# A change to a kernel

A Trainium2 kernel in Tile. Each change is traced through the code before it is run; then its result is given, and at the end why.

## The reference

~~~python
import math
import jax, jax.numpy as jnp
from jax import lax
import numpy as np
D_MODEL = 2048
BATCH = 1
SEQ = 256
DEPTH = 2
N_A_LAYERS = DEPTH // 2
N_B_LAYERS = DEPTH - N_A_LAYERS
RMS_EPS = 1e-6
E_A = D_MODEL
POOL_WINDOWS = (2, 4, 8, 16)
N_POOL_GROUPS = len(POOL_WINDOWS)
POOL_GROUP_DIM = E_A // N_POOL_GROUPS
HEAD_DIM = 128
HEADS_PER_GROUP = D_MODEL // HEAD_DIM
DILATED_PAIRS = ((128, 1), (512, 4), (2048, 16))
N_DIL_GROUPS = len(DILATED_PAIRS)
E_B = HEADS_PER_GROUP * HEAD_DIM
ROPE_THETA = 10000.0
NEG_INF = -1e30
kernel_name = "yoco_pool_dilated_hybrid"
def rmsnorm(x, g):
    xf = x.astype(jnp.float32)
    inv = lax.rsqrt(jnp.mean(xf * xf, axis=-1, keepdims=True) + RMS_EPS)
    return (xf * inv).astype(x.dtype) * g
def rope_tables(seq):
    inv_freq = 1.0 / (ROPE_THETA ** (jnp.arange(0, HEAD_DIM, 2, dtype=jnp.float32) / HEAD_DIM))
    ang = jnp.arange(seq, dtype=jnp.float32)[:, None] * inv_freq[None, :]
    return jnp.cos(ang), jnp.sin(ang)
def apply_rope(t, cos, sin):
    tf = t.astype(jnp.float32)
    t1, t2 = tf[..., : HEAD_DIM // 2], tf[..., HEAD_DIM // 2:]
    c, s = cos[None, :, None, :], sin[None, :, None, :]
    return jnp.concatenate([t1 * c - t2 * s, t2 * c + t1 * s], axis=-1).astype(t.dtype)
def multiscale_causal_pool(u):
    b, s, _ = u.shape
    u4 = u.reshape(b, s, N_POOL_GROUPS, POOL_GROUP_DIM)
    csum = jnp.cumsum(u4.astype(jnp.float32), axis=1)
    csum = jnp.concatenate([jnp.zeros_like(csum[:, :1]), csum], axis=1)
    win = jnp.asarray(POOL_WINDOWS, dtype=jnp.int32)
    t1 = jnp.arange(1, s + 1, dtype=jnp.int32)[:, None]
    lower = jnp.maximum(t1 - win[None, :], 0)
    c_lo = csum[:, lower, jnp.arange(N_POOL_GROUPS)[None, :], :]
    count = jnp.minimum(t1, win[None, :]).astype(jnp.float32)
    mean = (csum[:, 1:] - c_lo) / count[None, :, :, None]
    return (mean - u4.astype(jnp.float32)).astype(u.dtype)
def dilated_window_attention(q, k, v, window, dilation):
    b, s, h, hd = q.shape
    d = dilation
    nb = window // dilation
    m = s // d
    nblk = -(-m // nb)
    m_pad = nblk * nb
    def residues(t):
        return t.reshape(b, m, d, h, hd).transpose(0, 2, 3, 1, 4)
    qr, kr, vr = residues(q), residues(k), residues(v)
    qb = jnp.pad(qr, ((0, 0), (0, 0), (0, 0), (0, m_pad - m), (0, 0))).reshape(b, d, h, nblk, nb, hd)
    kv_pad = ((0, 0), (0, 0), (0, 0), (nb, m_pad - m), (0, 0))
    kp = jnp.pad(kr, kv_pad).reshape(b, d, h, nblk + 1, nb, hd)
    vp = jnp.pad(vr, kv_pad).reshape(b, d, h, nblk + 1, nb, hd)
    kb = jnp.concatenate([kp[:, :, :, :-1], kp[:, :, :, 1:]], axis=4)
    vb = jnp.concatenate([vp[:, :, :, :-1], vp[:, :, :, 1:]], axis=4)
    scores = jnp.einsum('bdhnqc,bdhnkc->bdhnqk', qb, kb).astype(jnp.float32) * (1.0 / math.sqrt(hd))
    r_idx = jnp.arange(nb)[:, None]
    c_idx = jnp.arange(2 * nb)[None, :]
    band = (c_idx >= r_idx) & (c_idx <= r_idx + nb)
    blk = jnp.arange(nblk)[:, None, None]
    mask = band[None] & (blk * nb + c_idx[None] >= nb)
    scores = jnp.where(mask[None, None, None], scores, NEG_INF)
    lse = jax.nn.logsumexp(scores, axis=-1)
    p = jnp.exp(scores - lse[..., None]).astype(v.dtype)
    out = jnp.einsum('bdhnqk,bdhnkc->bdhnqc', p, vb)
    out = out.reshape(b, d, h, m_pad, hd)[:, :, :, :m]
    lse = lse.reshape(b, d, h, m_pad)[:, :, :, :m]
    out = out.transpose(0, 3, 1, 2, 4).reshape(b, s, h, hd)
    lse = lse.transpose(0, 3, 1, 2).reshape(b, s, h)
    return out, lse
def setup_inputs(seed: int = 0) -> dict:
    key = jax.random.key(seed)
    ks = jax.random.split(key, 13)
    f32 = jnp.float32
    x = jax.random.normal(ks[0], (BATCH, SEQ, D_MODEL), f32)
    norm_a = 1.0 + 0.1 * jax.random.normal(ks[1], (N_A_LAYERS, D_MODEL), f32)
    w_in_a = jax.random.normal(ks[2], (N_A_LAYERS, D_MODEL, 2 * E_A), f32) * D_MODEL ** -0.5
    w_grp_a = jax.random.normal(ks[3], (N_A_LAYERS, N_POOL_GROUPS, POOL_GROUP_DIM, POOL_GROUP_DIM), f32) * POOL_GROUP_DIM ** -0.5
    scale_a = 1.0 + 0.1 * jax.random.normal(ks[4], (N_A_LAYERS, E_A), f32)
    w_out_a = jax.random.normal(ks[5], (N_A_LAYERS, E_A, D_MODEL), f32) * E_A ** -0.5
    norm_kv = 1.0 + 0.1 * jax.random.normal(ks[6], (D_MODEL,), f32)
    w_k = jax.random.normal(ks[7], (D_MODEL, E_B), f32) * D_MODEL ** -0.5
    w_v = jax.random.normal(ks[8], (D_MODEL, E_B), f32) * D_MODEL ** -0.5
    norm_b = 1.0 + 0.1 * jax.random.normal(ks[9], (N_B_LAYERS, D_MODEL), f32)
    w_in_b = jax.random.normal(ks[10], (N_B_LAYERS, D_MODEL, N_DIL_GROUPS * E_B + E_B), f32) * D_MODEL ** -0.5
    w_out_b = jax.random.normal(ks[11], (N_B_LAYERS, E_B, D_MODEL), f32) * E_B ** -0.5
    norm_f = 1.0 + 0.1 * jax.random.normal(ks[12], (D_MODEL,), f32)
    return {"x": x, "norm_a": norm_a, "w_in_a": w_in_a, "w_grp_a": w_grp_a, "scale_a": scale_a,
            "w_out_a": w_out_a, "norm_kv": norm_kv, "w_k": w_k, "w_v": w_v, "norm_b": norm_b,
            "w_in_b": w_in_b, "w_out_b": w_out_b, "norm_f": norm_f}
def reference(x, norm_a, w_in_a, w_grp_a, scale_a, w_out_a, norm_kv, w_k, w_v, norm_b, w_in_b, w_out_b, norm_f):
    b, s, _ = x.shape
    cos, sin = rope_tables(s)
    k_shared = None
    v_shared = None
    for layer in range(DEPTH):
        if layer < N_A_LAYERS:
            i = layer
            hdn = rmsnorm(x, norm_a[i])
            proj = hdn @ w_in_a[i]
            u, gate = proj[..., :E_A], proj[..., E_A:]
            pooled = multiscale_causal_pool(u)
            y = jnp.einsum('bsgc,gcd->bsgd', pooled, w_grp_a[i]).reshape(b, s, E_A) * scale_a[i]
            x = x + (y * jax.nn.silu(gate)) @ w_out_a[i]
            if layer == N_A_LAYERS - 1:
                kv_in = rmsnorm(x, norm_kv)
                k_shared = apply_rope((kv_in @ w_k).reshape(b, s, HEADS_PER_GROUP, HEAD_DIM), cos, sin)
                v_shared = (kv_in @ w_v).reshape(b, s, HEADS_PER_GROUP, HEAD_DIM)
        else:
            i = layer - N_A_LAYERS
            hdn = rmsnorm(x, norm_b[i])
            proj = hdn @ w_in_b[i]
            q_all = proj[..., : N_DIL_GROUPS * E_B].reshape(b, s, N_DIL_GROUPS, HEADS_PER_GROUP, HEAD_DIM)
            gate = proj[..., N_DIL_GROUPS * E_B:]
            outs = []
            lses = []
            for g, (window, dilation) in enumerate(DILATED_PAIRS):
                q = apply_rope(q_all[:, :, g], cos, sin)
                o_g, lse_g = dilated_window_attention(q, k_shared, v_shared, window, dilation)
                outs.append(o_g)
                lses.append(lse_g)
            alpha = jax.nn.softmax(jnp.stack(lses, axis=0), axis=0)
            merged = jnp.sum(alpha[..., None].astype(x.dtype) * jnp.stack(outs, axis=0), axis=0)
            merged = merged.reshape(b, s, E_B)
            x = x + (merged * jax.nn.silu(gate)) @ w_out_b[i]
    return rmsnorm(x, norm_f)
_drawn_inputs = setup_inputs
def setup_inputs(seed=0):
    import zlib
    import numpy as np
    out = dict(_drawn_inputs(seed))
    spreads = {}
    factors = {'norm_kv': 3.938, 'norm_b': 3.834}
    for name, (base, spread) in spreads.items():
        noise = np.random.default_rng([zlib.crc32(name.encode()), seed]).standard_normal(out[name].shape)
        drawn = base * np.exp(spread * noise) if base else spread * noise
        out[name] = __import__('jax').numpy.asarray(drawn.astype(out[name].dtype))
    for name, factor in factors.items():
        out[name] = (out[name] * factor).astype(out[name].dtype)
    return out
~~~

## The kernel

This version passes the check below.

~~~python
import math
from contextlib import ExitStack
import numpy as np
import concourse.bass as bass
import concourse.tile as tile
from concourse import mybir
from concourse._compat import with_exitstack
F32 = mybir.dt.float32
F32R = mybir.dt.float32r
AF = mybir.ActivationFunctionType
ALU = mybir.AluOpType
P = 128
D = 2048
S = 256
KT = D // P
NH = 16
HD = 128
WINDOWS = (2, 4, 8, 16)
DILATED = ((128, 1), (512, 4), (2048, 16))
THETA = 10000.0
EPS = 1e-6
CW = 1024
SPLIT_AHEAD = 3
SPLIT_BUFS = 4
RAW_BUFS = 4
SLOTS = 54
def _units(w, cols):
    k = w.shape[0] // P
    t = w[:, cols].reshape(k, P, -1, P).transpose(2, 1, 0, 3)
    n = t.shape[0]
    return t.reshape(n, P, k * P // CW, CW).transpose(0, 2, 1, 3).reshape(-1, P, CW)
def _wide(w, cols):
    k = w.shape[0] // P
    t = w[:, cols].reshape(k // 2, 2, P, 512).transpose(0, 2, 1, 3)
    return t.reshape(-1, P, CW)
def _pack_weights(w_in_a, w_grp_a, w_out_a, w_k, w_v, w_in_b, w_out_b):
    parts = []
    for g in range(4):
        u = slice(512 * g, 512 * g + 512)
        parts.append(_wide(w_in_a, u) if g == 0 else _units(w_in_a, u))
        parts.append(_units(w_in_a, slice(D + 512 * g, D + 512 * g + 512)))
        parts.append(_wide(w_grp_a[g], slice(0, 512)))
    parts.append(_units(w_out_a, slice(0, D)))
    parts.append(_units(w_k, slice(0, D)))
    for j in range(4):
        parts.append(_wide(w_v, slice(512 * j, 512 * j + 512)))
    parts.append(_units(w_in_b, slice(3 * D, 4 * D)))
    for h in range(NH):
        for g in range(3):
            at = g * D + h * HD
            parts.append(_units(w_in_b, slice(at, at + HD)))
    first = _units(w_out_b, slice(0, 3 * P))
    parts.append(first[0::2])
    parts.append(first[1::2])
    parts.append(_units(w_out_b, slice(3 * P, D)))
    return np.ascontiguousarray(np.concatenate(parts, 0))
def _consts():
    half = HD // 2
    inv_freq = (1.0 / (THETA ** (np.arange(0, HD, 2, dtype=np.float32) / np.float32(HD)))).astype(np.float32)
    ang = inv_freq[:, None] * np.arange(S, dtype=np.float32)[None, :]
    cos, sin = np.cos(ang).astype(np.float32), np.sin(ang).astype(np.float32)
    c = np.concatenate([cos, cos], 0)
    s = np.concatenate([-sin, sin], 0)
    q = np.arange(S)[:, None]
    k = np.arange(S)[None, :]
    masks = []
    for window, dil in DILATED:
        ok = (k <= q) & ((q - k) % dil == 0) & (q - k <= window)
        masks.append(np.where(ok, 0.0, -1e30).astype(np.float32))
    m0 = np.concatenate([m[:P, :P] for m in masks], 1)
    m1 = np.concatenate([m[P:, :] for m in masks], 1)
    late = np.ascontiguousarray(np.concatenate([c, s, m0, m1], 1))
    rc = np.concatenate([1.0 / np.minimum(np.arange(1, 17), w) for w in WINDOWS]).astype(np.float32)
    early = np.ascontiguousarray(
        np.concatenate([np.eye(P, dtype=np.float32), np.broadcast_to(rc, (P, 64))], 1)
    )
    return early, late
@with_exitstack
def build(ctx: ExitStack, tc, w, xT, vecs, early, late, outT):
    nc = tc.nc
    V, A, G, T, SY = nc.vector, nc.scalar, nc.gpsimd, nc.tensor, nc.sync
    n_chunks = w.shape[0]
    const = ctx.enter_context(tc.tile_pool(name="const", bufs=1))
    acts = ctx.enter_context(tc.tile_pool(name="acts", bufs=1))
    wp = ctx.enter_context(tc.tile_pool(name="wp", bufs=1))
    work = ctx.enter_context(tc.tile_pool(name="work", bufs=2))
    ps = ctx.enter_context(tc.tile_pool(name="ps", bufs=1, space=bass.MemoryType.PSUM))
    raw, hi, lo = {}, {}, {}
    state = {"dma": 0, "split": 0}
    def load_to(c):
        while state["dma"] < min(c, n_chunks):
            i = state["dma"]
            raw[i] = wp.tile([P, CW], F32, tag="raw", name=f"raw{i}", bufs=RAW_BUFS)
            SY.dma_start(raw[i], w[i])
            state["dma"] += 1
    def split_to(c):
        while state["split"] < min(c, n_chunks):
            i = state["split"]
            load_to(i + 1)
            hi[i] = wp.tile([P, CW], F32R, tag="hi", name=f"hi{i}", bufs=SPLIT_BUFS)
            lo[i] = wp.tile([P, CW], F32R, tag="lo", name=f"lo{i}", bufs=SPLIT_BUFS)
            A.activation(hi[i], raw[i], AF.Copy)
            V.tensor_tensor(lo[i], raw[i], hi[i].bitcast(F32), ALU.subtract)
            del raw[i]
            state["split"] += 1
            load_to(i + 1 + RAW_BUFS)
    def need(c):
        split_to(c + 1 + SPLIT_AHEAD)
    vec = const.tile([P, 5 * KT], F32, name="vec")
    SY.dma_start(vec, vecs)
    g_a, s_a, g_kv, g_b, g_f = (vec[:, i * KT:(i + 1) * KT] for i in range(5))
    x = []
    for k in range(KT):
        xk = acts.tile([P, S], F32, tag="x", name=f"x{k}", bufs=KT)
        x.append(xk)
    def load_x(k):
        SY.dma_start(x[k], xT[k * P:(k + 1) * P, :])
    early_t = const.tile([P, 192], F32, name="early_t")
    late_t = const.tile([P, 512 + 3 * P + 3 * S], F32, name="late_t")
    ident = early_t[:, :P]
    cosT, sinT = late_t[:, :S], late_t[:, S:2 * S]
    mask0 = late_t[:, 512:512 + 3 * P]
    mask1 = late_t[:, 512 + 3 * P:]
    ones = const.tile([P, P], F32, name="ones")
    G.memset(ones, 1.0)
    for k in range(4):
        load_x(k)
        load_to(k // 2 + 1)
    def slot(dtype, name):
        return acts.tile([P, S], dtype, tag="s", name=name, bufs=SLOTS)
    def unit_bank(name):
        return ps.tile([P, 512], F32, tag="unit", name=name, bufs=3)
    def mm3(out, wh, wl, xs, first, last):
        xh, xl = xs
        T.matmul(out, wh, xh, start=first, stop=False)
        T.matmul(out, wh, xl, start=False, stop=False)
        T.matmul(out, wl, xh, start=False, stop=last)
    def chunk_mm(bank, c, xs, k0, ks, last_k=KT - 1):
        for k in ks:
            at = (k - k0) * P
            mm3(bank[:, :S], hi[c][:, at:at + P], lo[c][:, at:at + P], xs[k], k == 0, k == last_k)
    pos = {"c": 0}
    def unit(name, xs):
        bank = unit_bank(name)
        for j in range(2):
            c = pos["c"]
            need(c)
            chunk_mm(bank, c, xs, 8 * j, range(8 * j, 8 * j + 8))
            pos["c"] += 1
        return bank
    def split_x(tag, k, src, scale=None):
        if tag == "xs":
            t = acts.tile([P, 2 * S], F32R, tag=tag, name=f"{tag}{k}_{state['split']}", bufs=KT + 2)
            h, l = t[:, :S], t[:, S:]
        else:
            h, l = slot(F32R, f"{tag}h{k}"), slot(F32R, f"{tag}l{k}")
        if scale is None:
            A.activation(h, src, AF.Copy)
            V.tensor_tensor(l, src, h.bitcast(F32), ALU.subtract)
        else:
            A.activation(h, src, AF.Copy, scale=scale)
            V.scalar_tensor_tensor(l, src, scale, h.bitcast(F32), ALU.mult, ALU.subtract)
        return h, l
    def add_square(acc, src, first):
        sq = work.tile([P, S], F32, tag="sq", name="sq")
        if first:
            A.activation(acc, src, AF.Square)
        else:
            A.activation(sq, src, AF.Square)
            G.tensor_tensor(acc, acc, sq, ALU.add)
    def rms_columns(acc, name):
        b = ps.tile([P, 512], F32, tag="tp", name=f"col_{name}", bufs=1)
        for t in range(2):
            T.matmul(b[:, t:t + 1], acc[:, t * P:(t + 1) * P], ones[:, :1], start=True, stop=True)
        ms = const.tile([P, 2], F32, name=f"ms_{name}")
        V.tensor_scalar(ms, b[:, :2], 1.0 / D, EPS, ALU.mult, ALU.add)
        y = const.tile([P, 2], F32, name=f"y_{name}")
        tmp = const.tile([P, 2], F32, name=f"tmp_{name}")
        A.activation(tmp, ms, AF.Sqrt)
        V.reciprocal(y, tmp)
        V.tensor_tensor(tmp, y, y, ALU.mult)
        V.tensor_tensor(tmp, tmp, ms, ALU.mult)
        V.tensor_scalar(tmp, tmp, -0.5, 1.5, ALU.mult, ALU.add)
        V.tensor_tensor(y, y, tmp, ALU.mult)
        dg = work.tile([P, 2, P], F32, tag="dg", name=f"dg_{name}", bufs=1)
        for t in range(2):
            V.tensor_scalar(dg[:, t, :], ident, y[:, t:t + 1], None, ALU.mult)
        return y, dg
    def rms_broadcast(dg, name):
        b = ps.tile([P, 512], F32, tag="tp", name=f"bc_{name}", bufs=1)
        for t in range(2):
            T.matmul(b[:, t * P:(t + 1) * P], ones, dg[:, t, :], start=True, stop=True)
        return b[:, :S]
    acc_a = const.tile([P, S], F32, name="acc_a")
    xs = []
    first_banks = [ps.tile([P, 512], F32, tag=t, name=f"ub{i}", bufs=b)
                   for i, (t, b) in enumerate((("unit", 3), ("unit", 3), ("unit", 3), ("av", 1)))]
    for k in range(KT):
        xs.append(split_x("xs", k, x[k], g_a[:, k:k + 1]))
        add_square(acc_a, x[k], k == 0)
        if k % 2 == 0:
            need_c = k // 2
            split_to(need_c + 1)
        c = k // 2
        for n in range(4):
            at = (k % 2) * 512 + n * P
            mm3(first_banks[n][:, :S], hi[c][:, at:at + P], lo[c][:, at:at + P], xs[k], k == 0, k == KT - 1)
        if k + 4 < KT:
            load_x(k + 4)
            load_to((k + 4) // 2 + 1)
        if k == 8:
            SY.dma_start(early_t, early)
    pos["c"] = 8
    need(8)
    y_a, dg_a = rms_columns(acc_a, "a")
    inv_a = const.tile([P, S], F32, name="inv_a")
    ps_inv_a = rms_broadcast(dg_a, "a")
    V.tensor_copy(inv_a, ps_inv_a)
    pads = []
    for j in range(3):
        t = const.tile([P, 16 + S], F32, name=f"pad{j}")
        G.memset(t[:, :16], 0.0)
        pads.append(t)
    def pool_unit(bank, g, n):
        win = WINDOWS[g]
        V.tensor_tensor(pads[0][:, 16:], bank[:, :S], inv_a, ALU.mult)
        cur, step, at = pads[0], 1, 1
        while step < win:
            nxt = pads[at]
            V.tensor_tensor(nxt[:, 16:], cur[:, 16:], cur[:, 16 - step:16 + S - step], ALU.add)
            cur, at, step = nxt, 3 - at, step * 2
        u = pads[0][:, 16:]
        d = work.tile([P, S], F32, tag="pd", name="pd")
        V.scalar_tensor_tensor(d, cur[:, 16:], 1.0 / win, u, ALU.mult, ALU.subtract)
        V.tensor_tensor(d[:, :win], cur[:, 16:16 + win], early_t[:, P + 16 * g:P + 16 * g + win], ALU.mult)
        V.tensor_tensor(d[:, :win], d[:, :win], u[:, :win], ALU.subtract)
        return split_x("pl", f"{g}_{n}", d)
    zs = []
    for g in range(4):
        pooled, gates = [], []
        for n in range(4):
            bank = first_banks[n] if g == 0 else unit(f"u{g}_{n}", xs)
            pooled.append(pool_unit(bank, g, n))
        for n in range(4):
            bank = unit(f"ga{g}_{n}", xs)
            sg = slot(F32, f"sga{g}_{n}")
            V.tensor_tensor(sg, bank[:, :S], inv_a, ALU.mult)
            A.activation(sg, sg, AF.Silu)
            gates.append(sg)
        c = pos["c"]
        need(c)
        need(c + 1)
        for n in range(4):
            bank = unit_bank(f"y{g}_{n}")
            for k in range(4):
                at = (k % 2) * 512 + n * P
                cc = c + k // 2
                mm3(bank[:, :S], hi[cc][:, at:at + P], lo[cc][:, at:at + P], pooled[k], k == 0, k == 3)
            kz = 4 * g + n
            z = work.tile([P, S], F32, tag="zf", name="zf")
            V.scalar_tensor_tensor(z, bank[:, :S], s_a[:, kz:kz + 1], gates[n], ALU.mult, ALU.mult)
            zs.append(split_x("zs", kz, z))
        pos["c"] += 2
        if g == 0:
            SY.dma_start(late_t, late)
    acc_1 = const.tile([P, S], F32, name="acc_1")
    xkv = []
    for n in range(KT):
        bank = unit(f"xa{n}", zs)
        V.tensor_tensor(x[n], bank[:, :S], x[n], ALU.add)
        xkv.append(split_x("xs", n, x[n], g_kv[:, n:n + 1]))
        add_square(acc_1, x[n], n == 0)
    ci = const.tile([P, S], F32, name="ci")
    si = const.tile([P, S], F32, name="si")
    def rope(bank, out):
        sw = work.tile([P, S], F32, tag="sw", name="sw")
        A.activation(sw[:64], bank[64:, :S], AF.Copy)
        A.activation(sw[64:], bank[:64, :S], AF.Copy)
        V.tensor_tensor(out, bank[:, :S], ci, ALU.mult)
        V.tensor_tensor(sw, sw, si, ALU.mult)
        V.tensor_tensor(out, out, sw, ALU.add)
    kT = []
    banks = []
    inv_1 = const.tile([P, S], F32, name="inv_1")
    for h in range(NH):
        banks.append(unit(f"k{h}", xkv))
        if h == 0:
            y_1, dg_1 = rms_columns(acc_1, "1")
            continue
        if h == 1:
            b = rms_broadcast(dg_1, "1")
            V.tensor_tensor(ci, b, cosT, ALU.mult)
            V.tensor_tensor(si, b, sinT, ALU.mult)
            A.activation(inv_1, b, AF.Copy)
        while banks:
            t = slot(F32, f"kT{len(kT)}")
            rope(banks.pop(0), t)
            kT.append(t)
    vt = [[], []]
    xb = []
    for j in range(4):
        b2 = [unit_bank(f"v{j}_{t}") for t in range(2)]
        for k in range(KT):
            c = pos["c"] + k // 2
            if k % 2 == 0:
                need(c)
            wh = hi[c][:, (k % 2) * 512:(k % 2) * 512 + 512]
            wl = lo[c][:, (k % 2) * 512:(k % 2) * 512 + 512]
            for t in range(2):
                xh, xl = (part[:, t * P:(t + 1) * P] for part in xkv[k])
                T.matmul(b2[t], xh, wh, start=k == 0, stop=False)
                T.matmul(b2[t], xh, wl, start=False, stop=False)
                T.matmul(b2[t], xl, wh, start=False, stop=k == KT - 1)
            if j == 3:
                xb.append(split_x("xs", k, x[k], g_b[:, k:k + 1]))
        pos["c"] += 8
        for t in range(2):
            for half in range(2):
                v = slot(F32, f"vt{j}_{t}_{half}")
                A.activation(v, b2[t][:, half * S:half * S + S], AF.Copy, scale=y_1[:, t:t + 1])
                vt[t].append(v)
    gates = []
    for h in range(NH):
        bank = unit(f"gb{h}", xb)
        sg = slot(F32, f"sgb{h}")
        V.tensor_tensor(sg, bank[:, :S], inv_1, ALU.mult)
        A.activation(sg, sg, AF.Silu)
        gates.append(sg)
    q, sc, pm, pt, zb = {}, {}, {}, {}, {}
    qscale = 1.0 / math.sqrt(HD)
    def scores(h, g):
        if g == 0:
            sc[h] = (ps.tile([P, 512], F32, tag="sc0", name=f"sc0_{h}", bufs=1),
                     ps.tile([P, 1024], F32, tag="sc1", name=f"sc1_{h}", bufs=1))
        a, b = sc[h]
        T.matmul(a[:, g * P:(g + 1) * P], q[h, g][:, :P], kT[h][:, :P], start=True, stop=True)
        T.matmul(b[:, g * S:(g + 1) * S], q[h, g][:, P:], kT[h], start=True, stop=True)
    def softmax(h):
        out = []
        for t, (b, mask, n) in enumerate(((sc[h][0], mask0, P), (sc[h][1], mask1, S))):
            e = work.tile([P, 3, n], F32, tag=f"e{t}", name="e")
            nm = work.tile([P, 1], F32, tag="nm", name="nm", bufs=4)
            sm = work.tile([P, 1], F32, tag="sm", name="sm", bufs=4)
            r = work.tile([P, 1], F32, tag="r", name="r", bufs=4)
            V.tensor_tensor_reduce(e, b[:, :3 * n].rearrange("p (g k) -> p g k", g=3),
                                   mask.rearrange("p (g k) -> p g k", g=3),
                                   -qscale, 3e38, ALU.add, ALU.min, accum_out=nm)
            A.activation(e, e, AF.Exp, bias=nm, scale=-1.0, accum_out=sm)
            V.reciprocal(r, sm)
            p = e[:, 0]
            V.tensor_tensor(p, p, e[:, 1], ALU.add)
            V.tensor_tensor(p, p, e[:, 2], ALU.add)
            V.tensor_scalar(p, p, r, None, ALU.mult)
            out.append(p)
        pm[h] = out
    def transposes(h):
        b = ps.tile([P, 512], F32, tag="tp", name=f"pt{h}", bufs=1)
        p0, p1 = pm.pop(h)
        T.transpose(b[:, :P], p0, ident)
        T.transpose(b[:, P:2 * P], p1[:, :P], ident)
        T.transpose(b[:, 2 * P:3 * P], p1[:, P:], ident)
        pt[h] = work.tile([P, 3 * P], F32, tag="pt", name="pt")
        A.activation(pt[h], b[:, :3 * P], AF.Copy)
    def values(h):
        b = ps.tile([P, 512], F32, tag="av", name=f"av{h}", bufs=1)
        at = slice((h % 2) * P, (h % 2) * P + P)
        p = pt.pop(h)
        T.matmul(b[:, :S], vt[0][h // 2][:, at], p[:, :S], start=True, stop=False)
        T.matmul(b[:, P:S], vt[1][h // 2][:, at], p[:, S:], start=False, stop=True)
        z = work.tile([P, S], F32, tag="zf", name="zf")
        V.tensor_tensor(z, b[:, :S], gates[h], ALU.mult)
        zb[h] = split_x("zs", h, z)
    def after(u):
        if u >= 1 and u - 1 < 3 * NH:
            scores((u - 1) // 3, (u - 1) % 3)
            if (u - 1) % 3 == 2:
                softmax((u - 1) // 3)
        if u % 3 == 2 and u // 3 >= 1:
            transposes(u // 3 - 1)
        if u % 3 == 0 and u // 3 >= 2:
            values(u // 3 - 2)
    for u in range(3 * NH):
        h, g = divmod(u, 3)
        bank = unit(f"q{h}_{g}", xb)
        q[h, g] = work.tile([P, S], F32, tag="q", name="q", bufs=4)
        rope(bank, q[h, g])
        after(u)
    acc_2 = const.tile([P, S], F32, name="acc_2")
    def residual(n, bank):
        V.tensor_tensor(x[n], bank[:, :S], x[n], ALU.add)
        add_square(acc_2, x[n], n == 0)
    b3 = [unit_bank(f"xb{n}") for n in range(3)]
    c0 = pos["c"]
    for n in range(3):
        need(c0 + n)
        chunk_mm(b3[n], c0 + n, zb, 0, range(8))
        after(3 * NH + n)
    for n in range(3):
        need(c0 + 3 + n)
        chunk_mm(b3[n], c0 + 3 + n, zb, 8, range(8, 14))
        if n == 1:
            values(NH - 1)
    for n in range(3):
        chunk_mm(b3[n], c0 + 3 + n, zb, 8, range(14, 16))
        residual(n, b3[n])
    pos["c"] += 6
    for n in range(3, KT):
        residual(n, unit(f"xb{n}", zb))
    y_2, dg_2 = rms_columns(acc_2, "2")
    b = rms_broadcast(dg_2, "2")
    for n in range(KT):
        V.scalar_tensor_tensor(x[n], x[n], g_f[:, n:n + 1], b, ALU.mult, ALU.mult)
        SY.dma_start(outT[n * P:(n + 1) * P, :], x[n])
def kernel(x, norm_a, w_in_a, w_grp_a, scale_a, w_out_a, norm_kv, w_k, w_v, norm_b, w_in_b, w_out_b, norm_f):
    import concourse.bacc as bacc
    from concourse.bass_utils import run_bass_kernel_spmd
    w = _pack_weights(w_in_a[0], w_grp_a[0], w_out_a[0], w_k, w_v, w_in_b[0], w_out_b[0])
    xT = np.ascontiguousarray(x[0].T)
    vecs = np.ascontiguousarray(np.concatenate(
        [v.reshape(KT, P).T for v in (norm_a[0], scale_a[0], norm_kv, norm_b[0], norm_f)], 1))
    early, late = _consts()
    arrays = {"w_dram": w, "xT_dram": xT, "vecs_dram": vecs, "early_dram": early, "late_dram": late}
    nc = bacc.Bacc("TRN2", target_bir_lowering=False, num_devices=1)
    args = [nc.dram_tensor(n, a.shape, mybir.dt.from_np(a.dtype), kind="ExternalInput").ap()
            for n, a in arrays.items()]
    out = nc.dram_tensor("out_dram", (D, S), F32, kind="ExternalOutput").ap()
    with tile.TileContext(nc) as tc:
        build(tc, *args, out)
    r = run_bass_kernel_spmd(nc, [arrays], core_ids=[0])
    return np.ascontiguousarray(r.results[0]["out_dram"].T).reshape(1, S, D)
~~~

## The check

Each version is built for the chip and then run in the instruction-level simulator with its race detector on. The run must end, and the outputs must be finite and agree with the reference within bounds. A version can fail by a data race, a semaphore race, a deadlock, NaN or inf, wrong values, a read of memory that it has not written, or a refusal by the build. The simulator fills memory that was never written with NaN and refuses most reads of bytes that still belong to an earlier tile. Tile gives a tile its slot at its first write; tiles of one tag take their slots in the order in which the code first writes them, while other ready work may be reordered; a deadlock over slots is found when the kernel is built.

## Change 1, to the kernel above

~~~diff
--- before.py
+++ after.py
@@ -23,7 +23,7 @@
 SPLIT_AHEAD = 3
 SPLIT_BUFS = 4
 RAW_BUFS = 4
-SLOTS = 54
+SLOTS = 33
 def _units(w, cols):
     k = w.shape[0] // P
     t = w[:, cols].reshape(k, P, -1, P).transpose(2, 1, 0, 3)
@@ -86,12 +86,18 @@
     work = ctx.enter_context(tc.tile_pool(name="work", bufs=2))
     ps = ctx.enter_context(tc.tile_pool(name="ps", bufs=1, space=bass.MemoryType.PSUM))
     raw, hi, lo = {}, {}, {}
-    state = {"dma": 0, "split": 0}
+    state = {"dma": 0, "split": 0, "use": 0}
+    half = CW // 2
     def load_to(c):
         while state["dma"] < min(c, n_chunks):
             i = state["dma"]
             raw[i] = wp.tile([P, CW], F32, tag="raw", name=f"raw{i}", bufs=RAW_BUFS)
-            SY.dma_start(raw[i], w[i])
+            if i == 0:
+                SY.dma_start(raw[i][:, :half], w[i][:, :half])
+                load_x(0)
+                SY.dma_start(raw[i][:, half:], w[i][:, half:])
+            else:
+                SY.dma_start(raw[i], w[i])
             state["dma"] += 1
     def split_to(c):
         while state["split"] < min(c, n_chunks):
@@ -99,79 +105,86 @@
             load_to(i + 1)
             hi[i] = wp.tile([P, CW], F32R, tag="hi", name=f"hi{i}", bufs=SPLIT_BUFS)
             lo[i] = wp.tile([P, CW], F32R, tag="lo", name=f"lo{i}", bufs=SPLIT_BUFS)
-            A.activation(hi[i], raw[i], AF.Copy)
-            V.tensor_tensor(lo[i], raw[i], hi[i].bitcast(F32), ALU.subtract)
+            for at in (slice(0, half), slice(half, CW)) if i == 0 else (slice(0, CW),):
+                A.activation(hi[i][:, at], raw[i][:, at], AF.Copy)
+                V.tensor_tensor(lo[i][:, at], raw[i][:, at], hi[i][:, at].bitcast(F32), ALU.subtract)
             del raw[i]
             state["split"] += 1
-            load_to(i + 1 + RAW_BUFS)
     def need(c):
         split_to(c + 1 + SPLIT_AHEAD)
+        load_to(c + 1 + SPLIT_AHEAD + RAW_BUFS)
     vec = const.tile([P, 5 * KT], F32, name="vec")
-    SY.dma_start(vec, vecs)
+    A.dma_start(vec, vecs)
     g_a, s_a, g_kv, g_b, g_f = (vec[:, i * KT:(i + 1) * KT] for i in range(5))
-    x = []
-    for k in range(KT):
-        xk = acts.tile([P, S], F32, tag="x", name=f"x{k}", bufs=KT)
-        x.append(xk)
+    x_all = acts.tile([P, KT, S], F32, name="x_all")
+    x = [x_all[:, k, :] for k in range(KT)]
     def load_x(k):
         SY.dma_start(x[k], xT[k * P:(k + 1) * P, :])
     early_t = const.tile([P, 192], F32, name="early_t")
     late_t = const.tile([P, 512 + 3 * P + 3 * S], F32, name="late_t")
     ident = early_t[:, :P]
-    cosT, sinT = late_t[:, :S], late_t[:, S:2 * S]
+    ci, si = late_t[:, :S], late_t[:, S:2 * S]
     mask0 = late_t[:, 512:512 + 3 * P]
     mask1 = late_t[:, 512 + 3 * P:]
     ones = const.tile([P, P], F32, name="ones")
     G.memset(ones, 1.0)
-    for k in range(4):
-        load_x(k)
-        load_to(k // 2 + 1)
-    def slot(dtype, name):
-        return acts.tile([P, S], dtype, tag="s", name=name, bufs=SLOTS)
-    def unit_bank(name):
-        return ps.tile([P, 512], F32, tag="unit", name=name, bufs=3)
-    def mm3(out, wh, wl, xs, first, last):
-        xh, xl = xs
-        T.matmul(out, wh, xh, start=first, stop=False)
-        T.matmul(out, wh, xl, start=False, stop=False)
-        T.matmul(out, wl, xh, start=False, stop=last)
-    def chunk_mm(bank, c, xs, k0, ks, last_k=KT - 1):
+    acc = const.tile([P, S], F32, name="acc")
+    inv = const.tile([P, S], F32, name="inv")
+    load_to(1)
+    load_x(1)
+    load_to(2)
+    load_x(2)
+    load_x(3)
+    def slot(shape, dtype, name):
+        return acts.tile([P, *shape], dtype, tag="s", name=name, bufs=SLOTS)
+    def bank_of(name, tag="unit"):
+        return ps.tile([P, 2, S], F32, tag=tag, name=name, bufs=3 if tag == "unit" else 1)
+    def mm_h(bank, wh, xk, first):
+        T.matmul(bank, wh, xk, start=first, stop=False)
+    def mm_l(bank, wl, xk, last):
+        T.matmul(bank[:, 1], wl, xk[:, 0], start=False, stop=last)
+    def chunk_mm(bank, c, xs, k0, ks):
         for k in ks:
             at = (k - k0) * P
-            mm3(bank[:, :S], hi[c][:, at:at + P], lo[c][:, at:at + P], xs[k], k == 0, k == last_k)
-    pos = {"c": 0}
+            mm_h(bank, hi[c][:, at:at + P], xs[k], k == 0)
+            mm_l(bank, lo[c][:, at:at + P], xs[k], k == KT - 1)
     def unit(name, xs):
-        bank = unit_bank(name)
+        bank = bank_of(name)
         for j in range(2):
-            c = pos["c"]
+            c = state["use"]
             need(c)
             chunk_mm(bank, c, xs, 8 * j, range(8 * j, 8 * j + 8))
-            pos["c"] += 1
+            state["use"] += 1
         return bank
-    def split_x(tag, k, src, scale=None):
-        if tag == "xs":
-            t = acts.tile([P, 2 * S], F32R, tag=tag, name=f"{tag}{k}_{state['split']}", bufs=KT + 2)
-            h, l = t[:, :S], t[:, S:]
-        else:
-            h, l = slot(F32R, f"{tag}h{k}"), slot(F32R, f"{tag}l{k}")
+    def total(bank):
+        t = work.tile([P, S], F32, tag="tot", name="tot", bufs=3)
+        A.activation(t, bank[:, 1], AF.Copy)
+        V.tensor_tensor(t, bank[:, 0], t, ALU.add)
+        return t
+    def split_x(t, src, scale=None):
+        h, l = t[:, 0], t[:, 1]
         if scale is None:
             A.activation(h, src, AF.Copy)
             V.tensor_tensor(l, src, h.bitcast(F32), ALU.subtract)
         else:
             A.activation(h, src, AF.Copy, scale=scale)
             V.scalar_tensor_tensor(l, src, scale, h.bitcast(F32), ALU.mult, ALU.subtract)
-        return h, l
-    def add_square(acc, src, first):
-        sq = work.tile([P, S], F32, tag="sq", name="sq")
+        return t
+    def xs_tile(name):
+        return acts.tile([P, 2, S], F32R, tag="xs", name=name, bufs=KT + 1)
+    def add_square(src, first):
         if first:
             A.activation(acc, src, AF.Square)
         else:
+            sq = work.tile([P, S], F32, tag="sq", name="sq")
             A.activation(sq, src, AF.Square)
             G.tensor_tensor(acc, acc, sq, ALU.add)
-    def rms_columns(acc, name):
-        b = ps.tile([P, 512], F32, tag="tp", name=f"col_{name}", bufs=1)
+    def rms_columns(name, parts):
+        b = bank_of(f"col_{name}", "tp")[:, 0]
         for t in range(2):
-            T.matmul(b[:, t:t + 1], acc[:, t * P:(t + 1) * P], ones[:, :1], start=True, stop=True)
+            for i, part in enumerate(parts):
+                T.matmul(b[:, t:t + 1], part[:, t * P:(t + 1) * P], ones[:, :1],
+                         start=i == 0, stop=i == len(parts) - 1)
         ms = const.tile([P, 2], F32, name=f"ms_{name}")
         V.tensor_scalar(ms, b[:, :2], 1.0 / D, EPS, ALU.mult, ALU.add)
         y = const.tile([P, 2], F32, name=f"y_{name}")
@@ -187,159 +200,190 @@
             V.tensor_scalar(dg[:, t, :], ident, y[:, t:t + 1], None, ALU.mult)
         return y, dg
     def rms_broadcast(dg, name):
-        b = ps.tile([P, 512], F32, tag="tp", name=f"bc_{name}", bufs=1)
+        b = bank_of(f"bc_{name}", "tp")[:, 0]
         for t in range(2):
             T.matmul(b[:, t * P:(t + 1) * P], ones, dg[:, t, :], start=True, stop=True)
-        return b[:, :S]
-    acc_a = const.tile([P, S], F32, name="acc_a")
-    xs = []
-    first_banks = [ps.tile([P, 512], F32, tag=t, name=f"ub{i}", bufs=b)
-                   for i, (t, b) in enumerate((("unit", 3), ("unit", 3), ("unit", 3), ("av", 1)))]
-    for k in range(KT):
-        xs.append(split_x("xs", k, x[k], g_a[:, k:k + 1]))
-        add_square(acc_a, x[k], k == 0)
-        if k % 2 == 0:
-            need_c = k // 2
-            split_to(need_c + 1)
-        c = k // 2
-        for n in range(4):
-            at = (k % 2) * 512 + n * P
-            mm3(first_banks[n][:, :S], hi[c][:, at:at + P], lo[c][:, at:at + P], xs[k], k == 0, k == KT - 1)
-        if k + 4 < KT:
-            load_x(k + 4)
-            load_to((k + 4) // 2 + 1)
-        if k == 8:
-            SY.dma_start(early_t, early)
-    pos["c"] = 8
-    need(8)
-    y_a, dg_a = rms_columns(acc_a, "a")
-    inv_a = const.tile([P, S], F32, name="inv_a")
-    ps_inv_a = rms_broadcast(dg_a, "a")
-    V.tensor_copy(inv_a, ps_inv_a)
+        return b
     pads = []
     for j in range(3):
-        t = const.tile([P, 16 + S], F32, name=f"pad{j}")
+        t = slot([16 + S], F32, f"pad{j}")
         G.memset(t[:, :16], 0.0)
         pads.append(t)
     def pool_unit(bank, g, n):
         win = WINDOWS[g]
-        V.tensor_tensor(pads[0][:, 16:], bank[:, :S], inv_a, ALU.mult)
+        V.tensor_tensor(pads[0][:, 16:], total(bank), inv, ALU.mult)
         cur, step, at = pads[0], 1, 1
         while step < win:
             nxt = pads[at]
             V.tensor_tensor(nxt[:, 16:], cur[:, 16:], cur[:, 16 - step:16 + S - step], ALU.add)
             cur, at, step = nxt, 3 - at, step * 2
         u = pads[0][:, 16:]
-        d = work.tile([P, S], F32, tag="pd", name="pd")
+        d = work.tile([P, S], F32, tag="zf", name="pd")
         V.scalar_tensor_tensor(d, cur[:, 16:], 1.0 / win, u, ALU.mult, ALU.subtract)
         V.tensor_tensor(d[:, :win], cur[:, 16:16 + win], early_t[:, P + 16 * g:P + 16 * g + win], ALU.mult)
         V.tensor_tensor(d[:, :win], d[:, :win], u[:, :win], ALU.subtract)
-        return split_x("pl", f"{g}_{n}", d)
-    zs = []
-    for g in range(4):
-        pooled, gates = [], []
+        return split_x(slot([2, S], F32R, f"pool{g}_{n}"), d)
+    def gate_unit(bank, out):
+        V.tensor_tensor(out, total(bank), inv, ALU.mult)
+        A.activation(out, out, AF.Silu)
+    xs = []
+    sc1 = ps.tile([P, 4, S], F32, tag="sc1", name="first", bufs=1)
+    first = [bank_of("first_av", "av"), bank_of("first_sc0", "sc0"), sc1[:, :2], sc1[:, 2:]]
+    for k in range(KT):
+        c = k // 2
+        if k == 0:
+            split_to(1)
+        xs.append(split_x(xs_tile(f"xs{k}"), x[k], g_a[:, k:k + 1]))
+        if k % 2 == 0:
+            split_to(c + 2)
+            load_to(c + 4)
+        add_square(x[k], k == 0)
+        at = (k % 2) * 512
         for n in range(4):
-            bank = first_banks[n] if g == 0 else unit(f"u{g}_{n}", xs)
-            pooled.append(pool_unit(bank, g, n))
+            mm_h(first[n], hi[c][:, at + n * P:at + n * P + P], xs[k], k == 0)
         for n in range(4):
-            bank = unit(f"ga{g}_{n}", xs)
-            sg = slot(F32, f"sga{g}_{n}")
-            V.tensor_tensor(sg, bank[:, :S], inv_a, ALU.mult)
-            A.activation(sg, sg, AF.Silu)
-            gates.append(sg)
-        c = pos["c"]
+            mm_l(first[n], lo[c][:, at + n * P:at + n * P + P], xs[k], k == KT - 1)
+        if k + 4 < KT:
+            load_x(k + 4)
+        if k == 10:
+            SY.dma_start(early_t, early)
+    state["use"] = 8
+    pooled, gates, zs = {}, {}, []
+    def u_units(g):
+        for n in range(4):
+            pooled[g, n] = pool_unit(unit(f"u{g}_{n}", xs), g, n)
+    def gate_tile(g, n):
+        pair = slot([2, S], F32, f"sga{g}_{n}") if n % 2 == 0 else gates[g, n - 1][0]
+        gates[g, n] = pair, pair[:, n % 2]
+        return pair[:, n % 2]
+    def group_units(g):
+        c = state["use"]
         need(c)
         need(c + 1)
         for n in range(4):
-            bank = unit_bank(f"y{g}_{n}")
+            bank = bank_of(f"y{g}_{n}")
             for k in range(4):
                 at = (k % 2) * 512 + n * P
                 cc = c + k // 2
-                mm3(bank[:, :S], hi[cc][:, at:at + P], lo[cc][:, at:at + P], pooled[k], k == 0, k == 3)
+                mm_h(bank, hi[cc][:, at:at + P], pooled[g, k], k == 0)
+                mm_l(bank, lo[cc][:, at:at + P], pooled[g, k], k == 3)
             kz = 4 * g + n
             z = work.tile([P, S], F32, tag="zf", name="zf")
-            V.scalar_tensor_tensor(z, bank[:, :S], s_a[:, kz:kz + 1], gates[n], ALU.mult, ALU.mult)
-            zs.append(split_x("zs", kz, z))
-        pos["c"] += 2
-        if g == 0:
-            SY.dma_start(late_t, late)
-    acc_1 = const.tile([P, S], F32, name="acc_1")
+            V.scalar_tensor_tensor(z, total(bank), s_a[:, kz:kz + 1], gates[g, n][1], ALU.mult, ALU.mult)
+            zs.append(split_x(slot([2, S], F32R, f"zs{kz}"), z))
+        state["use"] += 2
+    banks = []
+    for n in range(3):
+        banks.append(unit(f"ga0_{n}", xs))
+        if n == 0:
+            y_a, dg = rms_columns("a", [acc])
+        if n == 1:
+            A.activation(inv, rms_broadcast(dg, "a"), AF.Copy)
+    gate_unit(banks[0], gate_tile(0, 0))
+    gate_unit(banks[1], gate_tile(0, 1))
+    bank = unit("ga0_3", xs)
+    pooled[0, 0] = pool_unit(first[0], 0, 0)
+    gate_unit(banks[2], gate_tile(0, 2))
+    pooled[0, 1] = pool_unit(first[1], 0, 1)
+    gate_unit(bank, gate_tile(0, 3))
+    pooled[0, 2] = pool_unit(first[2], 0, 2)
+    pooled[0, 3] = pool_unit(first[3], 0, 3)
+    SY.dma_start(late_t, late)
+    for g in range(1, 4):
+        u_units(g)
+        group_units(g - 1)
+        for n in range(4):
+            gate_unit(unit(f"ga{g}_{n}", xs), gate_tile(g, n))
+    group_units(3)
+    def residual(n, bank):
+        V.tensor_tensor(x[n], bank[:, 0], x[n], ALU.add)
+        V.tensor_tensor(x[n], bank[:, 1], x[n], ALU.add)
     xkv = []
     for n in range(KT):
-        bank = unit(f"xa{n}", zs)
-        V.tensor_tensor(x[n], bank[:, :S], x[n], ALU.add)
-        xkv.append(split_x("xs", n, x[n], g_kv[:, n:n + 1]))
-        add_square(acc_1, x[n], n == 0)
-    ci = const.tile([P, S], F32, name="ci")
-    si = const.tile([P, S], F32, name="si")
+        residual(n, unit(f"xa{n}", zs))
+        xkv.append(split_x(xs_tile(f"xkv{n}"), x[n], g_kv[:, n:n + 1]))
+        add_square(x[n], n == 0)
     def rope(bank, out):
+        t = total(bank)
         sw = work.tile([P, S], F32, tag="sw", name="sw")
-        A.activation(sw[:64], bank[64:, :S], AF.Copy)
-        A.activation(sw[64:], bank[:64, :S], AF.Copy)
-        V.tensor_tensor(out, bank[:, :S], ci, ALU.mult)
+        A.activation(sw[:64], t[64:], AF.Copy)
+        A.activation(sw[64:], t[:64], AF.Copy)
+        V.tensor_tensor(out, t, ci, ALU.mult)
         V.tensor_tensor(sw, sw, si, ALU.mult)
         V.tensor_tensor(out, out, sw, ALU.add)
     kT = []
     banks = []
-    inv_1 = const.tile([P, S], F32, name="inv_1")
+    def k_tile(bank):
+        t = work.tile([P, S], F32, tag="zf", name="kf")
+        rope(bank, t)
+        kT.append(split_x(slot([2, S], F32R, f"kT{len(kT)}"), t))
     for h in range(NH):
         banks.append(unit(f"k{h}", xkv))
         if h == 0:
-            y_1, dg_1 = rms_columns(acc_1, "1")
+            y_1, dg = rms_columns("1", [acc])
             continue
         if h == 1:
-            b = rms_broadcast(dg_1, "1")
-            V.tensor_tensor(ci, b, cosT, ALU.mult)
-            V.tensor_tensor(si, b, sinT, ALU.mult)
-            A.activation(inv_1, b, AF.Copy)
+            b = rms_broadcast(dg, "1")
+            V.tensor_tensor(ci, b, ci, ALU.mult)
+            V.tensor_tensor(si, b, si, ALU.mult)
+            A.activation(inv, b, AF.Copy)
         while banks:
-            t = slot(F32, f"kT{len(kT)}")
-            rope(banks.pop(0), t)
-            kT.append(t)
+            k_tile(banks.pop(0))
     vt = [[], []]
     xb = []
     for j in range(4):
-        b2 = [unit_bank(f"v{j}_{t}") for t in range(2)]
+        b2 = [bank_of(f"v{j}_{t}").rearrange("p a b -> p (a b)") for t in range(2)]
         for k in range(KT):
-            c = pos["c"] + k // 2
+            c = state["use"] + k // 2
             if k % 2 == 0:
                 need(c)
             wh = hi[c][:, (k % 2) * 512:(k % 2) * 512 + 512]
             wl = lo[c][:, (k % 2) * 512:(k % 2) * 512 + 512]
             for t in range(2):
-                xh, xl = (part[:, t * P:(t + 1) * P] for part in xkv[k])
+                xh, xl = (xkv[k][:, i, t * P:(t + 1) * P] for i in range(2))
                 T.matmul(b2[t], xh, wh, start=k == 0, stop=False)
                 T.matmul(b2[t], xh, wl, start=False, stop=False)
                 T.matmul(b2[t], xl, wh, start=False, stop=k == KT - 1)
             if j == 3:
-                xb.append(split_x("xs", k, x[k], g_b[:, k:k + 1]))
-        pos["c"] += 8
+                xb.append(split_x(xs_tile(f"xb{k}"), x[k], g_b[:, k:k + 1]))
+        state["use"] += 8
         for t in range(2):
-            for half in range(2):
-                v = slot(F32, f"vt{j}_{t}_{half}")
-                A.activation(v, b2[t][:, half * S:half * S + S], AF.Copy, scale=y_1[:, t:t + 1])
-                vt[t].append(v)
-    gates = []
+            v = slot([512], F32, f"vt{j}_{t}")
+            A.activation(v, b2[t], AF.Copy, scale=y_1[:, t:t + 1])
+            vt[t].append(v)
+    sg = []
     for h in range(NH):
         bank = unit(f"gb{h}", xb)
-        sg = slot(F32, f"sgb{h}")
-        V.tensor_tensor(sg, bank[:, :S], inv_1, ALU.mult)
-        A.activation(sg, sg, AF.Silu)
-        gates.append(sg)
-    q, sc, pm, pt, zb = {}, {}, {}, {}, {}
+        if h % 2 == 0:
+            pair = slot([2, S], F32, f"sgb{h}")
+        sg.append(pair[:, h % 2])
+        gate_unit(bank, sg[h])
+    q, qs, k0, sc, pm, pt, zb = {}, {}, {}, {}, {}, {}, {}
     qscale = 1.0 / math.sqrt(HD)
+    def queries(h, g, bank):
+        q[h, g] = work.tile([P, S], F32, tag="q", name="q", bufs=3)
+        rope(bank, q[h, g])
+        t = qs[h, g] = work.tile([P, 2, P], F32R, tag="qs", name="qs", bufs=3)
+        A.activation(t[:, 0], q[h, g][:, P:], AF.Copy)
+        V.tensor_tensor(t[:, 1], q[h, g][:, P:], t[:, 0].bitcast(F32), ALU.subtract)
+        if g == 0:
+            k0[h] = work.tile([P, P], F32, tag="k0", name="k0")
+            V.tensor_tensor(k0[h], kT[h][:, 0, :P].bitcast(F32), kT[h][:, 1, :P].bitcast(F32), ALU.add)
     def scores(h, g):
         if g == 0:
             sc[h] = (ps.tile([P, 512], F32, tag="sc0", name=f"sc0_{h}", bufs=1),
                      ps.tile([P, 1024], F32, tag="sc1", name=f"sc1_{h}", bufs=1))
         a, b = sc[h]
-        T.matmul(a[:, g * P:(g + 1) * P], q[h, g][:, :P], kT[h][:, :P], start=True, stop=True)
-        T.matmul(b[:, g * S:(g + 1) * S], q[h, g][:, P:], kT[h], start=True, stop=True)
+        T.matmul(a[:, g * P:(g + 1) * P], q[h, g][:, :P], k0[h], start=True, stop=True)
+        out = b[:, g * S:(g + 1) * S]
+        T.matmul(out, qs[h, g][:, 0], kT[h][:, 0], start=True, stop=False)
+        T.matmul(out, qs[h, g][:, 0], kT[h][:, 1], start=False, stop=False)
+        T.matmul(out, qs[h, g][:, 1], kT[h][:, 0], start=False, stop=True)
     def softmax(h):
         out = []
         for t, (b, mask, n) in enumerate(((sc[h][0], mask0, P), (sc[h][1], mask1, S))):
+            nm = work.tile([P, 1], F32, tag="nm", name="nm", bufs=4)
             e = work.tile([P, 3, n], F32, tag=f"e{t}", name="e")
-            nm = work.tile([P, 1], F32, tag="nm", name="nm", bufs=4)
             sm = work.tile([P, 1], F32, tag="sm", name="sm", bufs=4)
             r = work.tile([P, 1], F32, tag="r", name="r", bufs=4)
             V.tensor_tensor_reduce(e, b[:, :3 * n].rearrange("p (g k) -> p g k", g=3),
@@ -362,14 +406,14 @@
         pt[h] = work.tile([P, 3 * P], F32, tag="pt", name="pt")
         A.activation(pt[h], b[:, :3 * P], AF.Copy)
     def values(h):
-        b = ps.tile([P, 512], F32, tag="av", name=f"av{h}", bufs=1)
-        at = slice((h % 2) * P, (h % 2) * P + P)
+        b = bank_of(f"av{h}", "av")[:, 0]
+        at = slice((h % 4) * P, (h % 4) * P + P)
         p = pt.pop(h)
-        T.matmul(b[:, :S], vt[0][h // 2][:, at], p[:, :S], start=True, stop=False)
-        T.matmul(b[:, P:S], vt[1][h // 2][:, at], p[:, S:], start=False, stop=True)
+        T.matmul(b, vt[0][h // 4][:, at], p[:, :S], start=True, stop=False)
+        T.matmul(b[:, P:], vt[1][h // 4][:, at], p[:, S:], start=False, stop=True)
         z = work.tile([P, S], F32, tag="zf", name="zf")
-        V.tensor_tensor(z, b[:, :S], gates[h], ALU.mult)
-        zb[h] = split_x("zs", h, z)
+        V.tensor_tensor(z, b, sg[h], ALU.mult)
+        zb[h] = split_x(slot([2, S], F32R, f"zb{h}"), z)
     def after(u):
         if u >= 1 and u - 1 < 3 * NH:
             scores((u - 1) // 3, (u - 1) % 3)
@@ -381,20 +425,24 @@
             values(u // 3 - 2)
     for u in range(3 * NH):
         h, g = divmod(u, 3)
-        bank = unit(f"q{h}_{g}", xb)
-        q[h, g] = work.tile([P, S], F32, tag="q", name="q", bufs=4)
-        rope(bank, q[h, g])
+        queries(h, g, unit(f"q{h}_{g}", xb))
         after(u)
-    acc_2 = const.tile([P, S], F32, name="acc_2")
-    def residual(n, bank):
-        V.tensor_tensor(x[n], bank[:, :S], x[n], ALU.add)
-        add_square(acc_2, x[n], n == 0)
-    b3 = [unit_bank(f"xb{n}") for n in range(3)]
-    c0 = pos["c"]
+    def last(n, bank):
+        residual(n, bank)
+        if n < KT - 1:
+            add_square(x[n], n == 0)
+        else:
+            A.activation(sq_last, x[n], AF.Square)
+        A.activation(x[n], x[n], AF.Copy, scale=g_f[:, n:n + 1])
+    sq_last = const.tile([P, S], F32, name="sq_last")
+    b3 = [bank_of(f"xb{n}") for n in range(3)]
+    c0 = state["use"]
     for n in range(3):
         need(c0 + n)
         chunk_mm(b3[n], c0 + n, zb, 0, range(8))
         after(3 * NH + n)
+    warm = const.tile([P, 1], F32, name="warm")
+    A.activation(warm, ones[:, :1], AF.Sqrt)
     for n in range(3):
         need(c0 + 3 + n)
         chunk_mm(b3[n], c0 + 3 + n, zb, 8, range(8, 14))
@@ -402,15 +450,19 @@
             values(NH - 1)
     for n in range(3):
         chunk_mm(b3[n], c0 + 3 + n, zb, 8, range(14, 16))
-        residual(n, b3[n])
-    pos["c"] += 6
+        last(n, b3[n])
+    state["use"] += 6
     for n in range(3, KT):
-        residual(n, unit(f"xb{n}", zb))
-    y_2, dg_2 = rms_columns(acc_2, "2")
-    b = rms_broadcast(dg_2, "2")
-    for n in range(KT):
-        V.scalar_tensor_tensor(x[n], x[n], g_f[:, n:n + 1], b, ALU.mult, ALU.mult)
-        SY.dma_start(outT[n * P:(n + 1) * P, :], x[n])
+        last(n, unit(f"xb{n}", zb))
+    y_2, dg = rms_columns("2", [acc, sq_last])
+    b = rms_broadcast(dg, "2")
+    A.activation(inv, b, AF.Copy)
+    for eng, bc, tiles in ((V, b, ((0, 4), (4, 8), (8, 11))), (G, inv, ((11, 14), (14, 16)))):
+        for n0, n1 in tiles:
+            eng.tensor_tensor(x_all[:, n0:n1], x_all[:, n0:n1],
+                              bc[:, None, :].to_broadcast([P, n1 - n0, S]), ALU.mult)
+            q_ = SY if eng is V else A
+            q_.dma_start(outT[n0 * P:n1 * P, :].rearrange("(n p) s -> p n s", p=P), x_all[:, n0:n1])
 def kernel(x, norm_a, w_in_a, w_grp_a, scale_a, w_out_a, norm_kv, w_k, w_v, norm_b, w_in_b, w_out_b, norm_f):
     import concourse.bacc as bacc
     from concourse.bass_utils import run_bass_kernel_spmd
~~~

### Trace

1. Hunks in order.
- Constants: `SLOTS` goes 54 to 33; tag "s" now holds [P,2,S] tiles of 2048 B.
- Loader: `raw[0]` is loaded and split in halves, and `need` now prefetches. `state["use"]` replaces `pos`.
- `x_all` replaces the x tiles, and `ci`, `si` become views of `late_t`. `acc` and `inv` are single tiles.
- Matmuls: `mm_h` writes both halves of a bank, `mm_l` the second half. `total` adds the halves. "xs" bufs go 18 to 17.
- Layer A: the first banks move to av, sc0 and sc1. The unit order becomes gates 0, then for g=1..3 `u_units(g)`, `group_units(g-1)`, gates g, and last `group_units(3)`.
- K, V, gates: kT is kept as hi/lo pairs, vt as 512-wide tiles, sg as pairs.
- Attention: `queries`, `qs`, `k0`, and three-term scores for the late rows.
- Tail: `last`, `sq_last`, `warm`, two-engine scaling and grouped stores.
- `_pack_weights` has no hunk. The headers go from `-23,7 +23,7` to `-86,12 +86,18` with no offset, so the function between them is unchanged.

2. Loader. `load_to` calls `load_x`, which is defined before the first call `load_to(1)`. Chunk 0 is written in two halves that cover columns 0..1023, and the split loop uses the same halves. `need(c)` splits through index c+3. With four hi slots, hi[c+3] takes the slot of hi[c-1], whose readers precede it. `load_to(c+8)` reaches raw c+7, whose slot comes from raw c+3, just split. In the first loop at k=0, `split_to(1)`, `split_to(2)` and `load_to(4)` run, using raw 0..3. At k=14, c=7 and `split_to(9)` makes hi[8] over hi[4], last used at k=9. This closes.

3. `need(c+1)` in `group_units` writes hi[c+4] in the slot of hi[c] before hi[c]'s readers are traced. Can it lock? Those readers need y0..y3 banks, and y3 needs y0's bank after `total`. That drain does not depend on hi[c+4], and other ready work may be scheduled ahead of a tile waiting for a slot. No dependency cycle exists.

4. PSUM. unit 3, tp 1, av 1, sc0 1 and sc1 2 give 8 banks. `mm_h` covers 2*256 = 512 fp32, one bank. `sc1[:, :2]` and `sc1[:, 2:]` are one bank each. `mm_h` with start at k=0 clears and sets the bits of all 512 columns, so `mm_l` on `bank[:, 1]` accumulates wl*xh onto wh*xl. The halves sum to the three products. By the Trainium skill's PSUM page, start clears a whole bank's bits; each bank here has one group open at a time. In `rms_columns("2", [acc, sq_last])`, column 0's group is finished before column 1 starts, so clearing its bits costs nothing.

5. SBUF bytes per partition.
- const: 320+768+6656+512+1024+1024+1024, plus ten small tiles at 32, is 11648.
- acts: 16384 + 33*2048 (67584) + 17*2048 (34816) = 118784.
- wp: 12*4096 = 49152.
- work: tot 3072, sq 2048, zf 2048, dg 1024, sw 2048, q 3072, qs 3072, k0 1024, e0 3072, e1 6144, three small tags 384, pt 3072 = 30080.
The total is 209664. The Trainium skill's SBUF page gives about 208 KiB usable, 212992. It fits by about 3,200 B.

6. Slots of tag "s". In layer A at g=3: pads 3, pooled 8, gates 4, zs 12 at most, 27. Later kT 16, vt 8 and sg 8 give 32, and zb0 is the 33rd. `values(h)` runs at u=3(h+2), after `scores(h+1, 2)`, so kT 0..h+1 are free. The live count is 32-(h+2)+(h+1) = 31. For "xs", xkv0 takes the 17th slot and xkv1 follows xs0, last read in gate unit 3. xb1 follows xkv0, last read at k=0 of j=3. This closes.

7. Chunk order in layer A. Which chunk does each consumer take? The packer appends per g, with `parts.append(_wide(w_grp_a[g], slice(0, 512)))` after u and gate. u is 8 chunks (16/2 wide for g=0, 4 blocks*2 otherwise), gate is 8, and grp is 4/2 = 2. The DRAM order is u0 0..7, gate0 8..15, grp0 16..17, u1 18..25, gate1 26..33, grp1 34..35, u2 36..43, and so on.

8. The kernel's order. `state["use"] = 8` after the first loop. Four `ga0` units take 8..15, leaving use = 16. Then `for g in range(1, 4):` begins with `u_units(g)`. `unit("u1_0", xs)` reads c=16 and c=17, which hold grp0, where w_in_a columns 512..639 were wanted. u1_1 reads 18, 19, the data of u1_0. u1_2 and u1_3 read 20..23.

9. Then `group_units(0)` reads `c = state["use"]` = 24, 25. Those chunks hold u1's fourth column block, yet they are used as `w_grp_a[0]`. Gate 1 then takes 26..33 correctly. For g=2, u2 takes 34..41 (grp1, then three blocks of u2) and group 1 takes 42, 43 (u2's last block). For g=3, u3 takes 52..59 and group 2 takes 60, 61. Gate 3 takes 62..69 and group 3 takes 70, 71, both right. The total consumed, 72, matches, so w_out_a onward is aligned.

10. Does anything remap the indices? `SY.dma_start(raw[i], w[i])` is straight, and `hi[c]` is keyed by the same i. `kernel` still calls the unchanged `_pack_weights`. Nothing permutes them. z for groups 0, 1 and 2 therefore uses wrong group weights, and u for groups 1..3 uses wrong columns.

11. Size of the error. The wrong chunks are finite normal weights of scale 2048^-0.5 or 512^-0.5, so no overflow arises. Three quarters of layer A's y values come from unrelated matrices. `residual` adds their projection, of order one half, to x, and the final norm does not remove it.

12. Remaining places. `late_t` is loaded before `V.tensor_tensor(ci, b, ci, ALU.mult)`, an elementwise in-place product. `early_t` is loaded at k=10, before `rms_columns("a")` reads `ident`. `k0[h]` is written at g=0, before scores(h,0). vt index h//4 with (h%4)*P matches the 512-wide V tiles. In the tail, VectorE reads PSUM `b` as its one PSUM input and GpSimd reads `inv` in SBUF, which respects the skill's rule that GpSimd cannot touch PSUM. The ranges 0..11 and 11..16 cover x once.

13. Weighing. Space, slots, banks and operand placement close. The consumption order of steps 7 to 9 disagrees with the unchanged packing on every schedule, without a race or an unwritten read. The version should build and run to the end, and its finite output should miss the reference.

Verdict before the run: it gives wrong values (chance of passing: 3 in 100).

### Result

The version gave wrong values.

~~~text
output 0 (1, 256, 2048): relative error 1.295e+00 (under 2e-2 is asked for); farthest at (0, 251, 1831): -2.8020243644714355 for 4.3296003341674805
~~~

## Trying a fix

Steps 7 to 10 found this fault: `_pack_weights` still emits `w_grp_a[g]` before the next `u`, while `group_units(g - 1)` follows `u_units(g)`. The relative error 1.295e+00, farthest at (0, 251, 1831), fits those finite, misplaced weights. The packer must follow the new consumption order.

~~~diff
--- before.py
+++ after.py
@@ -39,6 +39,8 @@
         u = slice(512 * g, 512 * g + 512)
         parts.append(_wide(w_in_a, u) if g == 0 else _units(w_in_a, u))
+        if g > 0:
+            parts.append(_wide(w_grp_a[g - 1], slice(0, 512)))
         parts.append(_units(w_in_a, slice(D + 512 * g, D + 512 * g + 512)))
-        parts.append(_wide(w_grp_a[g], slice(0, 512)))
+    parts.append(_wide(w_grp_a[3], slice(0, 512)))
     parts.append(_units(w_out_a, slice(0, D)))
     parts.append(_units(w_k, slice(0, D)))
~~~

The packed order becomes u0, gate0, u1, grp0, gate1, u2, grp1, gate2, u3, grp2, gate3, grp3, which is the order in which the kernel consumes chunks. The total stays 72, so later weights keep their indices. No tile, slot or instruction changes, so the build should behave as before. The remaining risk is a second numerical fault hidden behind the large error; the rotary, score, value and tail arithmetic shows none. Chance of passing: 95 in 100.

The patched version passed the check.

The pass confirms that realigning the packed order is enough, and that no further fault large enough to break the bounds lay behind the first; the patched version was not run on a chip. The patch cures the fault in `_pack_weights` alone and gives up no part of the change: the reordered units, slots and prefetch all stay. The single run does not prove the other hunks one by one.

## Why change 1 failed

The deciding rule, chunk i packed is chunk i consumed, comes from the code: a consumer names no weight and only takes the next index. Before the change, each group's u, gate and group units ran in the order in which the packer emitted them, so the unchecked agreement held. No race is involved, so a chip would compute with the same wrong weights (not run).

The trace in hindsight. The forecast before the first run was right, and steps 7 to 9 decided it: their index ranges hold when recounted.

Step 11 is false in "Three quarters of layer A's y values come from unrelated matrices". Groups 0 to 2 use wrong group weights and groups 1 to 3 use wrong u columns, so all four groups are wrong. Its "of order one half" is an estimate.

Step 6's 27 is a loose bound. The gates are stored in pairs, so a group holds 2 tiles, and the same sum gives at most 3 + 8 + 2 + 12 = 25. That is a bound too: in program order the pads are last read in `u_units(3)`, before `group_units(2)` adds its zs tiles. Its live count of 31 is not exact for every h either, because it leaves out the sg and vt tiles already released, and `values(15)` has no kT 16 to free, so the same sum gives 32 there. Both stay within 33 slots.

Step 2 is too wide in "whose readers precede it". In the tail, `need(c0 + 3 + n)` with n = 1 and 2 splits hi[c0+7] and hi[c0+8] into the slots of hi[c0+3] and hi[c0+4], whose readers for k = 14 and 15 stand later in the code. As in step 3, the new tile waits for those readers, and the build found no deadlock.

The first run already reached its output, which settles step 3's slot doubt and step 5's space sum for the build. The patched version leaves both as they were.

To carry over. When a change reorders units that draw chunks from one running counter, write the packed index ranges beside the consumed ones. An equal total, here 72, does not show that each consumer got its own weights.
